# Transformer block with three mixing branches, sigmoid-gated merge and feed-forward layer

A Trainium2 kernel in raw Bass, and a series of changes to it. Each change is traced through the code, then its result is given.

The kernel streams weight chunks through four `raw` slots, and splits each into a high part `wh` and a low part `wl` in two slots, so that each product is formed by three matmuls in `three`. The attention phase runs 96 units as a software pipeline: PE writes scores into banks 0 and 1, transposed probabilities into banks 2 and 3 and head outputs into banks 4 and 5, while the vector engine, Activation and GPSIMD do the softmax steps. Between units PE also computes 24 gate logits in banks 6 and 7, which Activation copies to `gl_out` and the sync queue stores to `gate_dram`. A merge loop then reads the logits back, applies the sigmoid, multiplies by the branch products and sums three branches into `mrg`, before the output product and the feed-forward layer. Every order between engines comes from counted semaphores such as `s_max`, `w_used`, `w_lo_dve`, `gl_copied`, `d_free` and `d_acc`.

## The inputs

The reference program's inputs, by name, type and shape:

~~~text
x: float32 [1, 512, 1024]
rel_bias: float32 [32, 16]
norm_mix_pre: float32 [1, 1024]
norm_mix_post: float32 [1, 1024]
norm_ffn_pre: float32 [1, 1024]
norm_ffn_post: float32 [1, 1024]
w_in: float32 [1, 1024, 7464]
nsa_pe_k: float32 [1, 32, 64]
nsa_pe_v: float32 [1, 32, 64]
nsa_cmp_k_w1: float32 [1, 2048, 64]
nsa_cmp_k_w2: float32 [1, 64, 64]
nsa_cmp_v_w1: float32 [1, 2048, 64]
nsa_cmp_v_w2: float32 [1, 64, 64]
gla_gate_w2: float32 [1, 16, 256]
gla_gate_b: float32 [1, 256]
gla_norm: float32 [1, 128]
w_branch_a: float32 [1, 512, 1024]
w_branch_b: float32 [1, 512, 1024]
w_branch_c: float32 [1, 512, 1024]
w_out: float32 [1, 1024, 1024]
w_ffn_in: float32 [1, 1024, 5632]
w_ffn_out: float32 [1, 2816, 1024]
~~~

## The kernel

This version passes the check below. Parts that the changes do not touch are left out, as marked.

~~~python
from contextlib import ExitStack
import numpy as np
import concourse.bass as bass
from concourse import mybir
F32 = mybir.dt.float32
F32R = mybir.dt.float32r
BF16 = mybir.dt.bfloat16
U16 = mybir.dt.uint16
U8 = mybir.dt.uint8
ALU = mybir.AluOpType
ACT = mybir.ActivationFunctionType
AX = mybir.AxisListType
P = 128
SEQ, D = 512, 1024
NT = SEQ // P
KD = D // P
HID = 2816
NF = HID // P
EPS = 1e-6
MASKED = -1e30
CHUNK = 1024
RAW_SLOTS, SPLIT_SLOTS = 4, 2
A_Q, A_KC, A_VC, A_KS, A_VS, A_KW, A_VW, A_G = 0, 512, 640, 768, 896, 1024, 1152, 1280
B_Q, B_K, B_V, B_R, B_LR = 1304, 1560, 1816, 2328, 2840
C_Q, C_K, C_V, M_G = 2856, 3368, 3880, 4392
STRAIGHT = ([("agl", 0), ("bq", 0), ("bq", 1), ("bk", 0), ("bk", 1)]
# ... lines 27 to 30 left out
C_MERGE = len(STRAIGHT)
N_GATES = 3 * KD
C_GATE = C_MERGE
C_BR = C_GATE + N_GATES
C_OUT = C_BR + N_GATES // 2
C_FIN = C_OUT + 8
C_FOUT = C_FIN + 2 * NF
N_CHUNKS = C_FOUT + NF
WIDTH = {"agl": KD * 64}
FIRST_MOBA = STRAIGHT.index(("cq", 0))
CMP_BACK = FIRST_MOBA + 4
# ... lines 42 to 45 left out
SBUF_BASE = 16512
KX_PARTS = [(odd, g) for odd in range(2) for g in range(2)]
LEVELS = [64, 32, 16, 8, 4, 2, 1]
def single_bank_chunks():
    index = {}
    for c, (kind, j) in enumerate(STRAIGHT):
        if kind not in ("bv", "br", "nv", "cv"):
            index[c] = len(index)
    return index
SINGLE = single_bank_chunks()
TM_USE = {"bv": 0, "br": 1, "ot": 2, "nv": 3, "cv": 4}
AUX = (["gates", "z0", "z1", "bT0", "bT1"] + [f"lv{l}_{t}" for l in range(8) for t in range(NT)]
       + ["kd0", "kd1", "o0", "s0", "o1", "s1", "o2", "s2", "o3", "cmp"])
AUX_AT = {name: i for i, name in enumerate(AUX)}
TILE_ORDER = (3, 0, 2, 1)
NSA_UNITS = [(br, 4 * g + p, i) for p in range(4) for g in range(2) for i in TILE_ORDER for br in ("s", "w")]
MOBA_UNITS = [("m", h, i) for h in range(8) for i in TILE_ORDER]
UNITS = NSA_UNITS + MOBA_UNITS
N_NSA = len(NSA_UNITS)
T_LAG, PV_LAG = 6, 8
DVE_BIAS = 9
STEPS = len(UNITS) + PV_LAG + 2
UNITS_PER_GATE = len(UNITS) // N_GATES
assert UNITS_PER_GATE * N_GATES == len(UNITS) and UNITS_PER_GATE == 4
def program(nc, wpack, small_d, rows_d, onehot_d, mask_d, x_d, out_d):
    ctx = ExitStack()
    with ctx:
        def sem(name):
            return ctx.enter_context(nc.semaphore(name))
        bank = [ctx.enter_context(nc.psum_tensor(f"bank{i}", [P, 512], F32)) for i in range(8)]
        def at(kib, name, shape, dt=F32):
            return nc.alloc_sbuf_tensor_at(name, shape, dt, offset=int(SBUF_BASE + kib * 1024))
        hh = at(0, "h_hi", [P, KD, SEQ], F32R)
        hl = at(16, "h_lo", [P, KD, SEQ], F32R)
        raw = at(32, "w_raw", [P, RAW_SLOTS, CHUNK])
        wh = at(48, "w_hi", [P, SPLIT_SLOTS, CHUNK], F32R)
# ... lines 82 to 95 left out
        cmpb = at(108, "cmpb", [P, NT, 8, 32])
        gl_out = at(108, "gl_out", [P, 2, SEQ])
        gl_in = at(128, "gl_in", [P, 4, SEQ])
        gate_dram = nc.dram_tensor("gate_logits", (N_GATES, P, SEQ), F32, kind="Internal").ap()
# ... lines 100 to 139 left out
        ocl = at(148, "oc_lo", [P, 4, SEQ], F32R)
        meh = at(156, "me_hi", [P, KD, SEQ], F32R)
        mel = at(172, "me_lo", [P, KD, SEQ], F32R)
        sig = at(188, "sig", [P, 2, SEQ])
        mrg = at(192, "mrg", [P, 2, SEQ])
# ... lines 145 to 167 left out
        sq_act, ms_ready, rstd_ready, xn_ready = sem("sq_act"), sem("ms_ready"), sem("rstd_ready"), sem("xn_ready")
        xn_act = sem("xn_act")
        xT_full, h_hi, h_lo = sem("xT_full"), sem("h_hi"), sem("h_lo")
        s_free = [sem("s_free4"), sem("s_free5")]
        s_hi = sem("s_hi")
        tm_done = sem("tm_done")
        tm_free = [sem(f"tm_free{t}") for t in range(NT)]
        aux_done = sem("aux_done")
        aux_free = [sem("aux_free6"), sem("aux_free7")]
        gate_ready, pe_col = sem("gate_ready"), sem("pe_col")
        softplus, ls_ready = sem("softplus"), sem("ls_ready")
        e_ready, ex_ready, z_ready = sem("e_ready"), sem("ex_ready"), sem("z_ready")
        kd_ready, o_sq, o_ms, o_rstd = sem("kd_ready"), sem("o_sq"), sem("o_ms"), sem("o_rstd")
        ot_hi = sem("ot_hi")
        ot_full = sem("ot_full")
        hid_u, hid_e, hid_ready, cmp_ready = sem("hid_u"), sem("hid_e"), sem("hid_ready"), sem("cmp_ready")
        cs_raw, cs_copied = sem("cs_raw"), sem("cs_copied")
        cs_full, cs_sub, cs_exp, cs_prob, cs_tr, cs_T = (sem("cs_full"), sem("cs_sub"), sem("cs_exp"),
                                                         sem("cs_prob"), sem("cs_tr"), sem("cs_T"))
        bias_ready, s_full, s_max, s_exp = sem("bias_ready"), sem("s_full"), sem("s_max"), sem("s_exp")
        s_rcp, s_prob, t_full, pv_done = sem("s_rcp"), sem("s_prob"), sem("t_full"), sem("pv_done")
        t_out = [sem("t_out_act"), sem("t_out_dve")]
        head_hi, head_lo = sem("head_hi"), sem("head_lo")
        gl_copied, p_full = sem("gl_copied"), sem("p_full")
        gl_stored = [sem("gl_stored0"), sem("gl_stored1")]
        gl_read = [sem(f"gl_read{i}") for i in range(4)]
        d_sig, d_free, d_acc, d_mh, d_ml = sem("d_sig"), sem("d_free"), sem("d_acc"), sem("d_mh"), sem("d_ml")
        y_full, y_sq, y_ms, y_rstd, x1_ready = sem("y_full"), sem("y_sq"), sem("y_ms"), sem("y_rstd"), sem("x1_ready")
        x_sq, x_ms, x_rstd, n_ready, n_T = sem("x_sq"), sem("x_ms"), sem("x_rstd"), sem("n_ready"), sem("n_T")
        n_hi, n_lo = sem("n_hi"), sem("n_lo")
        f_sig, f_free, a_hi, a_lo = sem("f_sig"), sem("f_free"), sem("a_hi"), sem("a_lo")
        z_full, z_sq, z_ms, z_rstd, out_ready = (sem("z_full"), sem("z_sq"), sem("z_ms"), sem("z_rstd"),
                                                 sem("out_ready"))
        pe_rows = sem("pe_rows")
        block = ctx.enter_context(nc.Block())
        def landed(eng, slot, turn):
            eng.wait_ge(w_in[slot], 16 * (turn + 1))
        def lo_split(eng, c):
            if c < C_MERGE:
                eng.wait_ge(w_lo_pool, c + 1)
            else:
                eng.wait_ge(w_lo_dve, c + 1 - C_MERGE)
        def single_out(eng, c):
            eng.wait_ge(s_free[SINGLE[c] % 2], SINGLE[c] // 2 + 1)
        def tile_done(eng, c, group, t):
            if t < NT - 1:
                eng.wait_ge(tm_done, 3 * group + t + 1)
            else:
                eng.wait_ge(w_used, c + 1)
        def y_tile_done(eng, t):
            if t < NT - 1:
                eng.wait_ge(y_full, t + 1)
            else:
                eng.wait_ge(w_used, C_OUT + 8)
        def aux_full(eng, name):
            eng.wait_ge(aux_done, AUX_AT[name] + 1)
        def aux_out(eng, name):
            eng.wait_ge(aux_free[AUX_AT[name] % 2], AUX_AT[name] // 2 + 1)
        def aux_bank(name):
            return bank[6 + AUX_AT[name] % 2]
        def kx_part(kx, ps, kv, odd, g):
            return (kx[64 * odd:64 * odd + 64, kv, :, 32 * g:32 * g + 32],
                    ps[64 * g:64 * g + 64, :].rearrange("p (n l o) -> p l n o", l=8, o=2)[:, :, :, odd])
        def pe_cols(kv):
            at_ = (S_PEK, S_PEV)[kv]
            return small[:, at_:at_ + 32].rearrange("p (l c) -> p l c", c=4)
        def input_bank(k):
            return bank[(k + 4) % 8]
        def single_bank(c):
            return bank[4 + SINGLE[c] % 2]
        def slot_of(kind, j=0):
            return STRAIGHT.index((kind, j))
        def qkv(u):
            br, h, i = UNITS[u]
            if br == "m":
                b, p = 64 * (h % 2), h // 2
                return (cqh[b:b + 64, p], cql[b:b + 64, p], kmh[b:b + 64, p], kml[b:b + 64, p],
                        cv[:, :, 64 * h:64 * h + 64])
            g, p, s = h // 4, h % 4, 0 if br == "s" else 1
            b = 64 * g
            return (aqh[b:b + 64, p], aql[b:b + 64, p], akh[b:b + 64, s], akl[b:b + 64, s],
                    av[:, :, 128 * s + 64 * g:128 * s + 64 * g + 64])
        def head_of(u):
            if u < N_NSA:
                return u // 8, u % 8 == 0, u % 8 == 7
            return 8 + (u - N_NSA) // 4, u % 4 == 0, u % 4 == 3
        def full_bias(eng, n):
            h = bias_head(n)
            eng.tensor_copy(fullb[:, n % 2, 0:256], band[:, h, 0:1].broadcast_to([P, 256])).then_inc(bias_ready, 1)
            eng.tensor_copy(fullb[:, n % 2, 256:512], band[:, h, :]).then_inc(bias_ready, 1)
        def score_bank(u):
            return bank[u % 2]
        def gate_bank(f):
            return bank[6 + f % 2]
        def bias_head(n):
            return UNITS[8 * n][1] if n < 8 else n
        def output_bank(n):
            b = 64 * (n % 2)
            return bank[4 + n % 2][b:b + 64, :]
        def head_rows(n):
            hi_, lo_ = (oah, oal) if n < 8 else (och, ocl)
            b, p = 64 * (n % 2), n % 8 // 2
            return hi_[b:b + 64, p, :], lo_[b:b + 64, p, :]
        def level_view(ap, s):
            return ap.rearrange("p (n u s) -> p n u s", u=2, s=s)
        def transposed_hi(sa, t):
            for half in range(2):
                sa.wait_ge(n_T, 2 * t + half + 1)
                sa.activation(hh[:, 4 * half:4 * half + 4, P * t:P * t + P],
                              bank[4 * half + t][:, :].rearrange("p (k c) -> p k c", k=4),
                              ACT.Copy).then_inc(n_hi, 1)
        def attention_act(sa, hi):
            for u in range(STEPS):
                if u < len(UNITS):
                    n = P * (UNITS[u][2] + 1)
                    sa.wait_ge(s_max, u + 1)
                    sa.activation(sc[:, u % 8, 0:n], sc[:, u % 8, 0:n], ACT.Exp, bias=ast[:, u % 8, 0:1],
                                  scale=-1.0, accum_out=ast[:, u % 8, 1:2]).then_inc(s_exp, 1)
                v = u - T_LAG
                if 0 <= v < len(UNITS) and v % 2 == 0:
                    n = P * (UNITS[v][2] + 1)
                    sa.wait_ge(t_full, v + 1)
                    if v >= 3:
                        sa.wait_ge(pv_done, v - 2)
                    sa.activation(pT[v % 3][:, 0:n], bank[2][:, 0:n], ACT.Copy).then_inc(t_out[0], 1)
                v = u - PV_LAG - 1
                if 0 <= v < len(UNITS) and head_of(v)[2]:
                    n = head_of(v)[0]
                    sa.wait_ge(pv_done, v + 1)
                    sa.activation(head_rows(n)[0], output_bank(n), ACT.Copy).then_inc(head_hi, 1)
                if u % 4 == 1 and 0 <= u // 4 - 1 < N_GATES:
                    f = u // 4 - 1
                    sa.wait_ge(w_used, C_GATE + f + 1)
                    if f >= 2:
                        sa.wait_ge(gl_stored[f % 2], 16 * (f // 2))
                    sa.activation(gl_out[:, f % 2, :], gate_bank(f)[:, :], ACT.Copy).then_inc(gl_copied, 1)
                    hi(C_GATE + f + 2)
        def transposed_lo(ve, t):
            for half in range(2):
                ve.wait_ge(n_hi, 2 * t + half + 1)
                ve.tensor_tensor(hl[:, 4 * half:4 * half + 4, P * t:P * t + P],
                                 bank[4 * half + t][:, :].rearrange("p (k c) -> p k c", k=4),
                                 hh[:, 4 * half:4 * half + 4, P * t:P * t + P].bitcast(F32),
                                 ALU.subtract).then_inc(n_lo, 1)
        def compressed_scores(ve, link):
            for t in range(NT):
                ve.wait_ge(cs_full, t // 2 + 1)
                ins = ve.tensor_tensor(pcs[:, 8 * t:8 * t + 8, :], bank[6 + t // 2][:, 256 * (t % 2):256 * (t % 2) + 256]
                                       .rearrange("p (h n) -> p h n", h=8), cmpb[:, t, :, :], ALU.add)
                link(ins)
            link(ve.tensor_reduce(cst[:, 0, :], pcs[:, :, :], AX.X, ALU.max))
            link(ve.tensor_scalar(cst[:, 0, :], cst[:, 0, :], -1e29, None, ALU.max))
            ve.tensor_tensor(pcs[:, :, :], pcs[:, :, :], cst[:, 0, :].unsqueeze(2).broadcast_to([P, 32, 32]),
                             ALU.subtract).then_inc(cs_sub, 1)
            ve.wait_ge(cs_exp, 1)
            link(ve.tensor_reduce(cst[:, 1, :], pcs[:, :, :], AX.X, ALU.add))
            link(ve.tensor_scalar(cst[:, 1, :], cst[:, 1, :], 1e-20, None, ALU.max))
            link(ve.reciprocal(cst[:, 2, :], cst[:, 1, :]))
# ... lines 326 to 331 left out
        def attention_dve(ve, link, lo):
            for u in range(STEPS):
                if u < len(UNITS):
# ... lines 335 to 341 left out
                    ve.tensor_tensor_reduce(sc[:, u % 8, 0:n], score_bank(u)[:, 0:n], fullb[:, k % 2, 512 - n:512],
                                            -1.0, 3e38, ALU.add, ALU.min, ast[:, u % 8, 0:1]).then_inc(s_max, 1)
                    if first and DVE_BIAS <= k + 1 < 16:
                        ve.wait_ge(s_max, u)
                        full_bias(ve, k + 1)
                v = u - 2
# ... lines 348 to 350 left out
                    if br == "m":
                        ve.reciprocal(ast[:, v % 8, 2:3], ast[:, v % 8, 1:2]).then_inc(s_rcp, 1)
                    else:
                        g = 3 * h + (1 if br == "s" else 2)
                        link(ve.reciprocal(ast[:, v % 8, 3:4], ast[:, v % 8, 1:2]))
                        ve.tensor_tensor(ast[:, v % 8, 2:3], ast[:, v % 8, 3:4], gate[:, i, g:g + 1],
                                         ALU.mult).then_inc(s_rcp, 1)
                v = u - T_LAG
                if 0 <= v < len(UNITS) and v % 2 == 1:
                    n = P * (UNITS[v][2] + 1)
                    ve.wait_ge(t_full, v + 1)
                    if v >= 3:
                        ve.wait_ge(pv_done, v - 2)
                    ve.tensor_copy(pT[v % 3][:, 0:n], bank[3][:, 0:n]).then_inc(t_out[1], 1)
                    if v == len(UNITS) - 1:
                        ve.wait_ge(t_out[0], len(UNITS) // 2)
                        ve.engine_nop().then_inc(d_free, 2)
                v = u - PV_LAG - 2
                if 0 <= v < len(UNITS) and head_of(v)[2]:
                    n = head_of(v)[0]
                    hi_, lo_ = head_rows(n)
                    ve.wait_ge(head_hi, n + 1)
                    ve.tensor_tensor(lo_, output_bank(n), hi_.bitcast(F32), ALU.subtract).then_inc(head_lo, 1)
                if u % 4 == 2 and 0 <= u // 4 - 1 < N_GATES:
                    lo(C_GATE + u // 4 + 1)
        def compressed_scores_pe(te, three):
            te.wait_ge(cmp_ready, 8)
            single_out(te, slot_of("aq", 3))
            single_out(te, slot_of("aq", 2))
            for g in range(2):
                r = slice(64 * g, 64 * g + 64)
                for p in range(4):
                    last = three(bank[6 + g][:, :], ckh[r, P * p:P * p + P], ckl[r, P * p:P * p + P], aqh[r, p, :],
                                 aql[r, p, :], p == 0, p == 3)
                last.then_inc(cs_raw, 1)
        def compressed_to_queries(te):
            for t in range(NT):
                te.wait_ge(cs_copied, 2)
                for g in range(2):
                    last = te.transpose(bank[6 + t // 2][:, 256 * (t % 2) + P * g:256 * (t % 2) + P * g + P],
                                        csT[:, g, P * t:P * t + P], ident[:, :])
                if t % 2 == 1:
                    last.then_inc(cs_full, 1)
        def compressed_transposes(te):
            te.wait_ge(cs_prob, 1)
            for k in range(2):
                for t in range(2 * k, 2 * k + 2):
                    for g in range(2):
                        last = te.transpose(bank[6 + k][:, (2 * (t % 2) + g) * P:(2 * (t % 2) + g) * P + P],
                                            pcs[:, 8 * t + 4 * g:8 * t + 4 * g + 4, :].rearrange("p h n -> p (h n)"),
                                            ident[:, :])
                last.then_inc(cs_tr, 1)
        def attention_pe(te, mm, three):
            for t in range(NT):
                te.wait_ge(tm_free[t], 5)
            for u in range(STEPS):
                if u < len(UNITS):
                    br, h, i = UNITS[u]
                    qh, ql, kh, kl, _ = qkv(u)
                    n, cols = P * (i + 1), slice(P * i, P * i + P)
                    if u >= 2:
                        te.wait_ge(s_max, u - 1)
                    three(score_bank(u)[:, 0:n], qh[:, cols], ql[:, cols], kh[:, 0:n], kl[:, 0:n], True,
                          True).then_inc(s_full, 1)
                v = u - T_LAG
                if 0 <= v < len(UNITS):
                    te.wait_ge(s_prob, v + 1)
                    if v >= 2:
                        te.wait_ge(t_out[v % 2], v // 2)
                    for j in range(UNITS[v][2] + 1):
                        last = te.transpose(bank[2 + v % 2][:, P * j:P * j + P], sc[:, v % 8, P * j:P * j + P],
                                            ident[:, :])
                    last.then_inc(t_full, 1)
                v = u - PV_LAG
                if 0 <= v < len(UNITS):
                    br, h, i = UNITS[v]
                    values = qkv(v)[4]
                    n, first, _ = head_of(v)
                    if v == 0:
                        single_out(te, slot_of("ck", 3))
                        single_out(te, slot_of("ck", 2))
                    if first and n >= 2:
                        te.wait_ge(head_lo, n - 1)
                    te.wait_ge(t_out[v % 2], v // 2 + 1)
                    out = output_bank(n)[:, P * i:P * i + P]
                    for j in range(i + 1):
                        last = mm(out, values[:, j, :], pT[v % 3][:, P * j:P * j + P], start=j == 0 and br != "w",
                                  stop=j == i and br == "m", skip_group_check=True)
                    if br == "w":
                        g, r = h // 4, 32 * (h % 4)
                        last = mm(out, cvv[r:r + 32, g, :], pcT[r:r + 32, i, g * P:g * P + P], start=False, stop=True,
                                  skip_group_check=True)
                    last.then_inc(pv_done, 1)
                if u < len(UNITS):
                    f, r = divmod(u, UNITS_PER_GATE)
                    c = C_GATE + f
                    if r == 0:
                        te.wait_ge(w_hi, c + 1)
                        lo_split(te, c)
                        if f == 0:
                            te.wait_ge(cs_T, 2)
                        if f >= 2:
                            te.wait_ge(gl_copied, f - 1)
                    for k in (2 * r, 2 * r + 1):
                        last = three(gate_bank(f)[:, :], wh[:, c % 2, k * P:k * P + P], wl[:, c % 2, k * P:k * P + P],
                                     hh[:, k, :], hl[:, k, :], k == 0, k == KD - 1)
                    if r == UNITS_PER_GATE - 1:
                        last.then_inc(w_used, 1)
        @block.sync
        def _(sp):
            sp.dma_start(small[:, :], small_d[:, :]).then_inc(small_in, 16)
            for t in range(NT):
                sp.dma_start(xs[:, t, :], x_d[t * P:(t + 1) * P, :]).then_inc(x_in[t], 16)
            def fetch(c):
                if c >= RAW_SLOTS:
                    sp.wait_ge(w_hi, c - RAW_SLOTS + 1)
                    lo_split(sp, c - RAW_SLOTS)
                sp.dma_start(raw[:, c % RAW_SLOTS, :], wpack[c, :, :]).then_inc(w_in[c % RAW_SLOTS], 16)
            def load_logits(f):
                if f >= 4:
                    sp.wait_ge(d_sig, f - 3)
                sp.dma_start(gl_in[:, f % 4, :], gate_dram[f, :, :]).then_inc(gl_read[f % 4], 16)
            for c in range(C_GATE + RAW_SLOTS):
                fetch(c)
            for f in range(N_GATES):
                fetch(C_GATE + f + RAW_SLOTS)
                sp.wait_ge(gl_copied, f + 1)
                sp.dma_start(gate_dram[f, :, :], gl_out[:, f % 2, :]).then_inc(gl_stored[f % 2], 16)
            first = C_BR + RAW_SLOTS
            for stored_half in gl_stored:
                sp.wait_ge(stored_half, 16 * N_GATES // 2)
            sp.wait_ge(s_max, len(UNITS))
            for f in range(4):
                load_logits(f)
            sp.dma_start(xr[:, :, :], x_d.rearrange("(t p) d -> p t d", p=P)).then_inc(xr_in, 16)
            sp.dma_start(wpost[:, :], rows_d[0, :, :]).then_inc(posts_in, 16)
            sp.dma_start(wfpre[:, :], rows_d[1, :, :]).then_inc(posts_in, 16)
            for j in range(N_GATES // 2):
                if first + j < C_OUT:
                    fetch(first + j)
                elif first + j < C_OUT + RAW_SLOTS:
                    fetch(first + j)
                for f in (2 * j + 4, 2 * j + 5):
                    if f < N_GATES:
                        load_logits(f)
            first = C_OUT + RAW_SLOTS
            with sp.Fori(0, (N_CHUNKS - first) // RAW_SLOTS) as i:
                for j in range(RAW_SLOTS):
                    c = first + j
                    sp.wait_ge(w_lo_dve, i * RAW_SLOTS + (c - RAW_SLOTS + 1 - C_MERGE))
                    sp.dma_start(raw[:, c % RAW_SLOTS, :],
                                 wpack[bass.ds(i * RAW_SLOTS + c, 1), :, :].rearrange("o p n -> (o p) n")
                                 ).then_inc(w_in[c % RAW_SLOTS], 16)
            for c in range(first + (N_CHUNKS - first) // RAW_SLOTS * RAW_SLOTS, N_CHUNKS):
                fetch(c)
            sp.dma_start(wfpost[:, :], rows_d[2, :, :]).then_inc(wfpost_in, 16)
            for t in range(NT):
                sp.wait_ge(out_ready, t + 1)
                sp.dma_start(out_d[0, t * P:(t + 1) * P, :], x1[:, t, :]).then_inc(stored, 16)
            sp.wait_ge(stored, 16 * NT)
        @block.gpsimd
        def _(pool):
# ... lines 513 to 526 left out
            pool.tensor_tensor(stat[:, 4:8], stat[:, 0:4], minus_half[:, 0:4], ALU.pow).then_inc(rstd_ready, 1)
            def lo(c):
                s, b = c % RAW_SLOTS, c % SPLIT_SLOTS
                n = WIDTH.get(STRAIGHT[c][0], CHUNK)
                landed(pool, s, c // RAW_SLOTS)
                pool.wait_ge(w_hi, c + 1)
                pool.tensor_tensor(wl[:, b, 0:n], raw[:, s, 0:n], wh[:, b, 0:n].bitcast(F32),
                                   ALU.subtract).then_inc(w_lo_pool, 1)
            def scale(u):
                n = P * (UNITS[u][2] + 1)
                pool.wait_ge(s_rcp, u + 1)
                pool.wait_ge(s_exp, u + 1)
                pool.tensor_tensor(sc[:, u % 8, 0:n], sc[:, u % 8, 0:n],
                                   ast[:, u % 8, 2:3].broadcast_to([P, n]), ALU.mult).then_inc(s_prob, 1)
            lo(0)
            lo(1)
            for c in range(C_MERGE):
                if c + 2 < C_MERGE:
                    lo(c + 2)
                k = c - slot_of("w1k")
                if 0 <= k < NT:
# ... lines 548 to 553 left out
            for u in range(len(UNITS)):
                scale(u)
                n, _, last = head_of(u)
                if last and n + 2 < DVE_BIAS:
                    full_bias(pool, n + 2)
            def y_power(t):
                pool.wait_ge(y_ms, t + 1)
                pool.tensor_tensor(stat[:, 8 + t:9 + t], stat[:, 4 + t:5 + t], minus_half[:, 0:1],
                                   ALU.pow).then_inc(y_rstd, 1)
            def x_power(t):
                pool.wait_ge(x_ms, t + 1)
                pool.tensor_tensor(stat[:, 24 + t:25 + t], stat[:, 20 + t:21 + t], minus_half[:, 0:1],
                                   ALU.pow).then_inc(x_rstd, 1)
# ... lines 567 to 578 left out
        def _(sa):
            sa.dma_start(onehot[:, :].bitcast(U16), onehot_d[:, :]).then_inc(onehot_in, 16)
            sa.dma_start(lmask[:, :, :], mask_d[:, :, :]).then_inc(mask_in, 16)
            def hi(c):
                s, b = c % RAW_SLOTS, c % SPLIT_SLOTS
                n = WIDTH.get(STRAIGHT[c][0], CHUNK) if c < C_MERGE else CHUNK
                landed(sa, s, c // RAW_SLOTS)
                if c >= SPLIT_SLOTS:
                    sa.wait_ge(w_used, c - SPLIT_SLOTS + 1)
                sa.activation(wh[:, b, 0:n], raw[:, s, 0:n], ACT.Copy).then_inc(w_hi, 1)
# ... lines 589 to 610 left out
            hi(1)
            for k in range(KD):
                sa.wait_ge(xT_full, k + 1)
                sa.activation(hh[:, k, :], input_bank(k)[:, :], ACT.Copy,
                              scale=small[:, S_PRE + k:S_PRE + k + 1]).then_inc(h_hi, 1)
            def prep_exp(l):
                sa.wait_ge(e_ready, 2 * l + 2)
                sa.activation(zz[:, l % 2, :], zz[:, l % 2, :], ACT.Exp).then_inc(ex_ready, 1)
            for c in range(C_MERGE):
# ... lines 620 to 643 left out
                elif kind == "ck":
                    sa.activation(kmh[:, j, :], ps[:, :], ACT.Copy).then_inc(s_hi, 1)
                elif kind == "bv" and j == 3:
                    for t in range(NT):
                        tile_done(sa, c, 0, t)
                        sa.activation(gv[:, t, :], bank[t][:, :], ACT.Copy).then_inc(tm_free[t], 1)
                elif kind == "br" and j == 3:
                    for t in range(NT):
                        tile_done(sa, c, 1, t)
                        sa.activation(gr[:, t, :], bank[t][:, :], ACT.Silu).then_inc(tm_free[t], 1)
                elif kind == "nv" and j == 1:
                    for t in range(NT):
                        tile_done(sa, c, 2, t)
                        sa.activation(av[:, t, :], bank[t][:, 0:256], ACT.Copy).then_inc(tm_free[t], 1)
                elif kind == "cv" and j == 3:
                    for t in range(NT):
                        tile_done(sa, c, 3, t)
# ... lines 661 to 708 left out
                if c == CMP_BACK:
                    for k in range(2):
                        sa.wait_ge(cs_tr, k + 1)
                        sa.activation(pcT[:, 2 * k:2 * k + 2, :].rearrange("p a b -> p (a b)"), bank[6 + k][:, :],
                                      ACT.Copy).then_inc(cs_T, 1)
            attention_act(sa, hi)
            for s in range(N_GATES):
                n, b = divmod(s, 3)
                sa.wait_ge(gl_read[s % 4], 16 * (s // 4 + 1))
                if s >= 2:
                    sa.wait_ge(d_free, s + 1)
                sa.activation(sig[:, s % 2, :], gl_in[:, s % 4, :], ACT.Sigmoid).then_inc(d_sig, 1)
                if s % 2 == 0 and s > 0:
                    hi(C_BR + s // 2 + 1)
                if b == 2:
                    sa.wait_ge(d_acc, 2 * n + 2)
                    sa.activation(meh[:, n, :], mrg[:, n % 2, :], ACT.Copy).then_inc(d_mh, 1)
            hi(C_OUT + 1)
# ... lines 727 to 735 left out
            def x_squares(t):
                if t > 0:
                    sa.wait_ge(x_sq, t)
                sa.wait_ge(x1_ready, t + 1)
                sa.activation(junk_x[:, :], x1[:, t, :], ACT.Square,
                              accum_out=stat[:, 28 + t:29 + t]).then_inc(x_sq, 1)
# ... lines 742 to 765 left out
            def act_hi(k):
                sa.wait_ge(f_free, k + 3)
                if k >= 2:
                    sa.wait_ge(w_used, C_FOUT + k - 1)
                sa.activation(ash[:, k % 2, :], act[:, k, :], ACT.Copy).then_inc(a_hi, 1)
# ... lines 771 to 793 left out
        def _(ve):
            chain = [0]
            def link(ins):
                chain[0] += 1
                ins.then_inc(dchain, 1)
                ve.wait_ge(dchain, chain[0])
# ... lines 800 to 816 left out
            for t in (0, 2, 3):
                ve.tensor_scalar(xs[:, t, :], xs[:, t, :], stat[:, 4 + t:5 + t], None, ALU.mult).then_inc(xn_ready, 1)
            for k in range(KD):
                ve.wait_ge(h_hi, k + 1)
                ve.scalar_tensor_tensor(out=hl[:, k, :], in0=input_bank(k)[:, :], scalar=small[:, S_PRE + k:S_PRE + k + 1],
                                        in1=hh[:, k, :].bitcast(F32), op0=ALU.mult,
                                        op1=ALU.subtract).then_inc(h_lo, 1)
            def lo(c):
                b = c % SPLIT_SLOTS
                ve.wait_ge(w_hi, c + 1)
                ve.tensor_tensor(wl[:, b, :], raw[:, c % RAW_SLOTS, :], wh[:, b, :].bitcast(F32),
                                 ALU.subtract).then_inc(w_lo_dve, 1)
# ... lines 829 to 853 left out
            def gla_pick(l):
                for t in range(NT):
                    aux_full(ve, f"lv{l}_{t}")
                    if l == 0 and t == 0:
                        ve.wait_ge(mask_in, 16)
                        ve.wait_ge(const_ready, 3)
# ... lines 860 to 864 left out
            for c in range(C_MERGE):
# ... lines 866 to 980 left out
                        hi_, lo_ = [m[64 * g:64 * g + 64, :].rearrange("r (p c) -> r p c", p=4)[:, :, 0:32]
                                    for m in (ckh, ckl)]
                        ve.wait_ge(const_ready, 5)
                        link(ve.tensor_copy(hi_, src))
                        link(ve.tensor_tensor(lo_, src, hi_.bitcast(F32), ALU.subtract))
                        for r in range(4):
                            ins = ve.tensor_copy(cvv[32 * r:32 * r + 32, g, :], ps_c[32 * g:32 * g + 32, 64:128])
                            ins.then_inc(cmp_ready, 1)
                if c == FIRST_MOBA:
                    compressed_scores(ve, link)
                if c + 2 >= C_MERGE:
                    lo(c + 2)
            attention_dve(ve, link, lo)
            for s in range(N_GATES):
                n, b = divmod(s, 3)
                m = mrg[:, n % 2, :]
                if s % 2 == 0 and s > 0:
                    lo(C_BR + s // 2 + 1)
                ve.wait_ge(d_sig, s + 1)
                if s % 2 == 0:
                    ve.wait_ge(p_full, s // 2 + 1)
                else:
                    ve.wait_ge(w_used, C_BR + s // 2 + 1)
                if b > 0 and 2 * n + b - 1 > 0:
                    ve.wait_ge(d_acc, 2 * n + b - 1)
                if b == 0 and n >= 2:
                    ve.wait_ge(d_ml, n - 1)
                ve.tensor_tensor(m if b == 0 else prod[:, :], sig[:, s % 2, :], bank[s % 4][:, :],
                                 ALU.mult).then_inc(d_free, 1)
                if b > 0:
                    ve.wait_ge(d_free, s + 3)
                    ve.tensor_tensor(m, m, prod[:, :], ALU.add).then_inc(d_acc, 1)
                if b == 2:
                    ve.wait_ge(d_mh, n + 1)
                    ve.tensor_tensor(mel[:, n, :], m, meh[:, n, :].bitcast(F32), ALU.subtract).then_inc(d_ml, 1)
            lo(C_OUT + 1)
            for m in range(7):
                lo(C_OUT + m + 2)
            def y_mean(t):
                ve.wait_ge(y_sq, 2 * t + 2)
                link(ve.tensor_tensor(stat[:, t:t + 1], stat[:, 48 + 2 * t:49 + 2 * t],
                                      stat[:, 49 + 2 * t:50 + 2 * t], ALU.add))
                ve.tensor_scalar(stat[:, 4 + t:5 + t], stat[:, t:t + 1], 1.0 / D, EPS, ALU.mult,
                                 ALU.add).then_inc(y_ms, 1)
            ve.wait_ge(xr_in, 16)
            ve.wait_ge(posts_in, 32)
            def residual(t):
                ve.wait_ge(y_rstd, t + 1)
                for half in range(2):
                    ins = ve.scalar_tensor_tensor(out=x1[:, t, 512 * half:512 * half + 512],
                                                  in0=bank[4 * (1 - half) + t][:, :], scalar=stat[:, 8 + t:9 + t],
                                                  in1=wpost[:, 512 * half:512 * half + 512], op0=ALU.mult,
                                                  op1=ALU.mult)
                link(ins)
                ve.tensor_tensor(x1[:, t, :], x1[:, t, :], xr[:, t, :], ALU.add).then_inc(x1_ready, 1)
            def x_mean(t):
                ve.wait_ge(x_sq, t + 1)
                ve.tensor_scalar(stat[:, 20 + t:21 + t], stat[:, 28 + t:29 + t], 1.0 / D, EPS, ALU.mult,
                                 ALU.add).then_inc(x_ms, 1)
            def normalised(t):
                ve.wait_ge(x_rstd, t + 1)
                ve.wait_ge(x1_ready, t + 1)
                ve.scalar_tensor_tensor(out=xn[:, t % 2, :], in0=x1[:, t, :], scalar=stat[:, 24 + t:25 + t],
                                        in1=wfpre[:, :], op0=ALU.mult, op1=ALU.mult).then_inc(n_ready, 1)
# ... lines 1045 to 1060 left out
            x_mean(3)
            lo(C_OUT + 9)
            normalised(3)
            transposed_lo(ve, 2)
# ... lines 1065 to 1078 left out
            def act_lo(k):
                ve.wait_ge(a_hi, k + 1)
                ve.tensor_tensor(asl[:, k % 2, :], act[:, k, :], ash[:, k % 2, :].bitcast(F32),
                                 ALU.subtract).then_inc(a_lo, 1)
            for k in range(4):
                act_lo(k)
                if k >= 2:
                    lo(C_FOUT + k)
            with ve.Fori(0, 4) as i:
                for k in range(4, 8):
# ... lines 1089 to 1095 left out
            for k in range(20, NF):
                act_lo(k)
                lo(C_FOUT + k)
            def z_mean(t):
                ve.wait_ge(z_sq, 2 * t + 2)
# ... lines 1101 to 1117 left out
        def _(te):
            mm = nc.tensor.matmul
            rows_done = [0]
            def other_rows(ins):
                rows_done[0] += 1
                ins.then_inc(pe_rows, 1)
                te.wait_ge(pe_rows, rows_done[0])
            def three(out, lh, ll, rh, rl, start, stop):
                mm(out, ll, rh, start=start, stop=False, skip_group_check=True)
                mm(out, lh, rl, start=False, stop=False, skip_group_check=True)
                return mm(out, lh, rh, start=False, stop=stop, skip_group_check=True)
            def feature_major(out, b, nk=KD, xh=hh, xl=hl, at_=0):
                for k in range(nk):
                    cols = slice(at_ + k * P, at_ + k * P + P)
                    last = three(out, wh[:, b, cols], wl[:, b, cols], xh[:, k, :], xl[:, k, :],
                                 k == 0, k == nk - 1)
                return last
# ... lines 1135 to 1154 left out
            te.wait_ge(table_out, 10)
            for k in range(KD):
                for t in range(NT):
                    last = te.transpose(input_bank(k)[:, t * P:t * P + P], xs[:, t, k * P:k * P + P], ident[:, :])
# ... lines 1159 to 1180 left out
            def token_major(c):
# ... lines 1182 to 1184 left out
                for t in range(NT):
# ... lines 1186 to 1188 left out
                    for k in range(nk):
                        cols = slice(k * width, k * width + width)
                        last = three(bank[t][:, 0:width], hh[:, nk * j + k, t * P:t * P + P],
                                     hl[:, nk * j + k, t * P:t * P + P], wh[:, b, cols], wl[:, b, cols],
                                     j == 0 and k == 0, j == n_j - 1 and k == nk - 1)
                    if j == n_j - 1 and t < NT - 1:
                        last.then_inc(tm_done, 1)
                return last
            def chunk(c):
# ... lines 1198 to 1205 left out
                if kind == "agl":
                    for k in range(KD):
                        te.wait_ge(h_lo, k + 1)
                        last = three(single_bank(c)[0:64, :], wh[:, b, 64 * k:64 * k + 64],
                                     wl[:, b, 64 * k:64 * k + 64], hh[:, k, :], hl[:, k, :], k == 0, k == KD - 1)
                elif kind in ("bv", "br", "nv", "cv"):
                    last = token_major(c)
# ... lines 1213 to 1312 left out
            branch = [(oah, oal), (obh, obl), (och, ocl)]
            for s in range(N_GATES):
                c, part = C_BR + s // 2, s % 2
                if part == 0:
# ... lines 1317 to 1324 left out
                feature_major(bank[s % 4][:, :], c % 2, nk=4, xh=xh, xl=xl,
                              at_=512 * part).then_inc(p_full if part == 0 else w_used, 1)
            for m in range(8):
                c = C_OUT + m
                half, q = m // 4, m % 4
                te.wait_ge(d_ml, 2 * q + 2)
                te.wait_ge(w_hi, c + 1)
                lo_split(te, c)
                if m == 4:
                    te.wait_ge(d_free, 26)
                for t in range(NT):
                    for k in range(2):
                        kk = 2 * q + k
                        cols = slice(512 * k, 512 * k + 512)
                        last = three(bank[4 * (1 - half) + t][:, :], meh[:, kk, t * P:t * P + P],
                                     mel[:, kk, t * P:t * P + P], wh[:, c % 2, cols], wl[:, c % 2, cols],
                                     q == 0 and k == 0, q == 3 and k == 1)
                    if m == 7 and t < NT - 1:
                        last.then_inc(y_full, 1)
                last.then_inc(w_used, 1)
# ... lines 1345 to 1401 left out
def bucket_of(distance):
    n = np.maximum(distance, 1).astype(np.float32)
    large = 16 + (np.log(n / np.float32(16)) / np.float32(np.log(8.0)) * 16).astype(np.int32)
    return np.where(distance < 16, distance, np.minimum(large, 31))
# ... lines 1406 to 1413 left out
def level_masks():
    j, i = np.arange(P)[:, None], np.arange(P)[None, :]
    masks = [(i // (2 * s) == j // (2 * s)) & (j // s % 2 == 0) & (i // s % 2 == 1) for s in LEVELS] + [i == j]
    return np.ascontiguousarray(np.stack(masks, 1).astype(np.uint16))
def pack_weights(a):
    w, out = a["w_in"][0], []
    packed = np.zeros((N_CHUNKS, P, CHUNK), np.float32)
    def tiles(m):
        k, n = m.shape
        return m.reshape(k // P, P, n).transpose(1, 0, 2).reshape(P, k // P * n)
    cols = {"bq": (B_Q, P), "bk": (B_K, P), "kc": (A_KC, P), "vc": (A_VC, P), "ks": (A_KS, P), "kw": (A_KW, P),
            "cq": (C_Q, P), "ck": (C_K, P), }
    for kind, j in STRAIGHT:
# ... lines 1427 to 1440 left out
        else:
            m = a["nsa_cmp_k_w1" if kind == "w1k" else "nsa_cmp_v_w1"][0]
            out.append(tiles(m))
    for n in range(KD):
        for b in range(3):
            out.append(tiles(w[:, M_G + D * b + P * n:M_G + D * b + P * n + P]))
    products = []
    for n in range(KD):
        for b, name in enumerate(("w_branch_a", "w_branch_b", "w_branch_c")):
            rows = a[name][0][:, P * n:P * n + P]
# ... lines 1451 to 1466 left out
def pack_small(a):
# ... lines 1468 to 1477 left out
    s[0:64, S_CV2:S_CV2 + 64] = a["nsa_cmp_v_w2"][0]
    s[:, S_PRE:S_PRE + KD] = a["norm_mix_pre"][0].reshape(KD, P).T
    return s
def kernel(**inputs):
# ... lines 1482 to 1490 left out
    args = [nc.dram_tensor(n, v.shape, mybir.dt.from_np(v.dtype), kind="ExternalInput").ap()
            for n, v in arrays.items()]
    args.append(nc.dram_tensor("x_out", (1, SEQ, D), F32, kind="ExternalOutput").ap())
# ... lines 1494 to 1496 left out
~~~

## The check

Each version is built for the chip and then run in the instruction-level simulator with its race detector on. The run must end, and the outputs must be finite and agree with the reference within bounds. A version can fail by a data race (a PSUM bank conflict among them), a semaphore race, a deadlock, NaN or inf, wrong values, a read of memory that it has not written, or a refusal by the build. The simulator fills memory that was never written with NaN and refuses most reads of bytes that still belong to an earlier tile.

## Change 1, to the kernel above

~~~diff
--- before.py
+++ after.py
@@ -451,7 +451,7 @@
                             te.wait_ge(cs_T, 2)
                         if f >= 2:
                             te.wait_ge(gl_copied, f - 1)
-                    for k in (2 * r, 2 * r + 1):
+                    for k in range(KD) if r == UNITS_PER_GATE - 1 else ():
                         last = three(gate_bank(f)[:, :], wh[:, c % 2, k * P:k * P + P], wl[:, c % 2, k * P:k * P + P],
                                      hh[:, k, :], hl[:, k, :], k == 0, k == KD - 1)
                     if r == UNITS_PER_GATE - 1:
~~~

The change issues all `KD` steps of a gate's logit product in the last of its four units, where before each unit issued two. Two things are to be checked: whether the waits taken at `r == 0` still cover every read of `wh` and `wl` and every write of `gate_bank(f)`, and whether `w_used` still rises once per gate, after the step that closes the accumulation.

`te.wait_ge(w_hi, c + 1)` and `lo_split(te, c)` run in unit `4f`; the eight calls of `three` for gate `f` run in unit `4f + 3`, later on the same PE queue. Slot `c % 2` of `wh` is refilled by `hi(c + 2)`, which waits for `w_used` at `c + 1`. The matching `lo(c + 2)` waits for `w_hi` at `c + 3`, so it follows that refill. Both slots therefore keep their contents until gate `f` is done. `gate_bank(f)` was last read by the copy of gate `f - 2`, and `gl_copied` at `f - 1` counts exactly the copies of gates 0 to `f - 2`. For gates 0 and 1, `cs_T` at 2 covers Activation's reads of banks 6 and 7.

`range(KD)` gives `k` from 0 to 7, so `k == 0` opens the sum and `k == KD - 1` closes it. `last.then_inc(w_used, 1)` stands under `r == UNITS_PER_GATE - 1`, right after step 7. It fires once per gate, 24 times in 96 units, and Activation awaits it in step `4f + 5`.

Verdict: it passes the check.

Result: the version passed the check.

## Change 2, to the kernel above

~~~diff
--- before.py
+++ after.py
@@ -188,8 +188,7 @@
         s_rcp, s_prob, t_full, pv_done = sem("s_rcp"), sem("s_prob"), sem("t_full"), sem("pv_done")
         t_out = [sem("t_out_act"), sem("t_out_dve")]
         head_hi, head_lo = sem("head_hi"), sem("head_lo")
-        gl_copied, p_full = sem("gl_copied"), sem("p_full")
-        gl_stored = [sem("gl_stored0"), sem("gl_stored1")]
+        gl_copied, gl_stored, p_full = sem("gl_copied"), sem("gl_stored"), sem("p_full")
         gl_read = [sem(f"gl_read{i}") for i in range(4)]
         d_sig, d_free, d_acc, d_mh, d_ml = sem("d_sig"), sem("d_free"), sem("d_acc"), sem("d_mh"), sem("d_ml")
         y_full, y_sq, y_ms, y_rstd, x1_ready = sem("y_full"), sem("y_sq"), sem("y_ms"), sem("y_rstd"), sem("x1_ready")
@@ -299,7 +298,7 @@
                     f = u // 4 - 1
                     sa.wait_ge(w_used, C_GATE + f + 1)
                     if f >= 2:
-                        sa.wait_ge(gl_stored[f % 2], 16 * (f // 2))
+                        sa.wait_ge(gl_stored, 16 * (f - 1))
                     sa.activation(gl_out[:, f % 2, :], gate_bank(f)[:, :], ACT.Copy).then_inc(gl_copied, 1)
                     hi(C_GATE + f + 2)
         def transposed_lo(ve, t):
@@ -475,10 +474,9 @@
             for f in range(N_GATES):
                 fetch(C_GATE + f + RAW_SLOTS)
                 sp.wait_ge(gl_copied, f + 1)
-                sp.dma_start(gate_dram[f, :, :], gl_out[:, f % 2, :]).then_inc(gl_stored[f % 2], 16)
+                sp.dma_start(gate_dram[f, :, :], gl_out[:, f % 2, :]).then_inc(gl_stored, 16)
             first = C_BR + RAW_SLOTS
-            for stored_half in gl_stored:
-                sp.wait_ge(stored_half, 16 * N_GATES // 2)
+            sp.wait_ge(gl_stored, 16 * N_GATES)
             sp.wait_ge(s_max, len(UNITS))
             for f in range(4):
                 load_logits(f)
@@ -1001,14 +999,12 @@
                     ve.wait_ge(p_full, s // 2 + 1)
                 else:
                     ve.wait_ge(w_used, C_BR + s // 2 + 1)
-                if b > 0 and 2 * n + b - 1 > 0:
-                    ve.wait_ge(d_acc, 2 * n + b - 1)
-                if b == 0 and n >= 2:
-                    ve.wait_ge(d_ml, n - 1)
                 ve.tensor_tensor(m if b == 0 else prod[:, :], sig[:, s % 2, :], bank[s % 4][:, :],
                                  ALU.mult).then_inc(d_free, 1)
                 if b > 0:
                     ve.wait_ge(d_free, s + 3)
+                    if b == 2:
+                        ve.wait_ge(d_acc, 2 * n + 1)
                     ve.tensor_tensor(m, m, prod[:, :], ALU.add).then_inc(d_acc, 1)
                 if b == 2:
                     ve.wait_ge(d_mh, n + 1)
~~~

The change counts all stores of gate logits on one `gl_stored`, and replaces the merge loop's `d_acc` and `d_ml` waits before the multiply with a `d_acc` wait before the second add. Two things are to be checked: whether `gl_stored` at `16 * (f - 1)` proves that store `f - 2` has finished reading `gl_out`, and whether each multiply overwrites `prod` or `mrg` only after their earlier readers are done.

Store `f` is issued once `gl_copied` reaches `f + 1`, and SP does not wait for store `f - 1` in between. Activation makes copy 1 in step 9 and reaches copy 2 in step 13, so stores 0 and 1 can both be in flight when copy 2 waits for `gl_stored` at 16. The Trainium skill, page "DMA: Bandwidth & Descriptors", states that a DMA's 16 counts come from engines that finish independently, and that two DMAs sharing a semaphore can fill each other's count. Counts from store 1 can thus complete the 16 while store 0 still reads `gl_out` slot 0. The wait does not prove store 0 finished, and copy 2 overwrites that slot.

The merge loop loses a guard too. The add at `s = 1` reads `prod` and the multiply at `s = 2` writes it, after printed waits on `w_hi`, `d_sig` and `p_full`, none of which counts that add; the new `d_acc` wait stands behind that multiply. This loop follows `attention_dve`, so the store count, already wrong in attention step 13, is met first.

Verdict: it fails with a semaphore race.

Result: the version failed with a semaphore race.

~~~text
SemaphoreRace: Activation (I-1354) waits for semaphore $182 gl_stored >= 16, which can be met by SP (I-257) (incremented it to 16) and also by SP (I-262) (incremented it to 32): on hardware the wait may pass after either.
~~~

## Change 3, on top of change 1

~~~diff
--- before.py
+++ after.py
@@ -371,8 +371,6 @@
                     hi_, lo_ = head_rows(n)
                     ve.wait_ge(head_hi, n + 1)
                     ve.tensor_tensor(lo_, output_bank(n), hi_.bitcast(F32), ALU.subtract).then_inc(head_lo, 1)
-                if u % 4 == 2 and 0 <= u // 4 - 1 < N_GATES:
-                    lo(C_GATE + u // 4 + 1)
         def compressed_scores_pe(te, three):
             te.wait_ge(cmp_ready, 8)
             single_out(te, slot_of("aq", 3))
@@ -408,8 +406,10 @@
                     br, h, i = UNITS[u]
                     qh, ql, kh, kl, _ = qkv(u)
                     n, cols = P * (i + 1), slice(P * i, P * i + P)
-                    if u >= 2:
-                        te.wait_ge(s_max, u - 1)
+                    if u == 2:
+                        te.wait_ge(cs_T, 2)
+                    if u >= 4:
+                        te.wait_ge(s_max, u - 3)
                     three(score_bank(u)[:, 0:n], qh[:, cols], ql[:, cols], kh[:, 0:n], kl[:, 0:n], True,
                           True).then_inc(s_full, 1)
                 v = u - T_LAG
~~~

The change drops the `lo` call from `attention_dve`, and has the score matmul of unit `u` wait for `s_max` at `u - 3` instead of `u - 1`, with a `cs_T` wait at unit 2. Two things are to be checked: whether `score_bank(u)` has been read for unit `u - 2` before it is rewritten, and whether `w_lo_dve` reaches every count that `lo_split` awaits.

`score_bank(u)` is `bank[u % 2]`, so units 0 and 2 share bank 0. Unit 0 has `i = 3`: PE writes 512 columns, and `ve.tensor_tensor_reduce` reads them and raises `s_max` to 1. Unit 2 has `i = 0` and writes the first 128 columns after `te.wait_ge(cs_T, 2)` alone. PE already passed that count in unit 0, at `f == 0`, and `cs_T` rises before `attention_act`, from reads of banks 6 and 7. The `lo_split` of gate 0 needs only a `lo` issued ahead of `attention_dve`. Nothing puts unit 0's read before unit 2's write. By the Trainium skill, page "PSUM — Partial Sum Buffer", a PE write and a vector read on one bank and quadrant at once collide.

`w_lo_dve` stands at 2 when `attention_dve` starts, from `lo(C_MERGE)` and `lo(C_MERGE + 1)`. The removed call is the only printed `lo` there, while gate 2 awaits 3 in unit 8. PE would block on this second fault, but six units after the conflict on bank 0.

Verdict: it fails with a data race.

Result: the version failed with a data race.

~~~text
PsumBankConflict: PSUM bank conflict (core 0): DVE READ(bank0) and the earlier PE WRITE(bank0) both use PSUM bank 0, partitions 0-31, and nothing orders them: the earlier instruction is PE instruction #1653 and engine DVE is only synchronized with PE instructions through #1647. Two engines may not access one 2048-byte PSUM bank within the same 32-partition quadrant at the same time, reads included and whether or not their bytes overlap (here partitions 0-127 on PE and 0-127 on DVE): the bank is one single-ported RAM per partition and the hardware does not arbitrate. On trn2 the NEFF runs to completion and NRT reports TRAINIUM_NC_ERROR_TYPE_PSUM_COLLISION (NRT_EXEC_COMPLETED_WITH_ERR, code 1004), a colliding read can return corrupted data and a colliding Activation or DVE write is mostly dropped; measured for every pairing of a PE write, an Activation read or write and a DVE read or write in one block, clean across quadrants and across banks. Order the two with a semaphore wait, or put them on different banks. (neuron-cc's scheduler fences such pairs, in a pass concourse does not run; Tile serializes the accesses to each PSUM bank.)
[cut]
~~~

## Change 4, to the kernel above

~~~diff
--- before.py
+++ after.py
@@ -371,8 +371,6 @@
                     hi_, lo_ = head_rows(n)
                     ve.wait_ge(head_hi, n + 1)
                     ve.tensor_tensor(lo_, output_bank(n), hi_.bitcast(F32), ALU.subtract).then_inc(head_lo, 1)
-                if u % 4 == 2 and 0 <= u // 4 - 1 < N_GATES:
-                    lo(C_GATE + u // 4 + 1)
         def compressed_scores_pe(te, three):
             te.wait_ge(cmp_ready, 8)
             single_out(te, slot_of("aq", 3))
@@ -408,8 +406,10 @@
                     br, h, i = UNITS[u]
                     qh, ql, kh, kl, _ = qkv(u)
                     n, cols = P * (i + 1), slice(P * i, P * i + P)
-                    if u >= 2:
-                        te.wait_ge(s_max, u - 1)
+                    if u == 2:
+                        te.wait_ge(cs_T, 2)
+                    if u >= 4:
+                        te.wait_ge(s_max, u - 3)
                     three(score_bank(u)[:, 0:n], qh[:, cols], ql[:, cols], kh[:, 0:n], kl[:, 0:n], True,
                           True).then_inc(s_full, 1)
                 v = u - T_LAG
~~~

The change removes the `lo` call at the end of the `attention_dve` loop body, and loosens the score matmul's `s_max` wait by two units, adding a `cs_T` wait at unit 2. Two things are to be checked: whether each gate chunk's `wl` is still written and counted in `w_lo_dve`, and whether the `s_max` wait still protects the two banks of `score_bank` from being overwritten before they are read.

Before `attention_dve`, the loop over `range(C_MERGE)` calls `lo(c + 2)` for its last two values of `c`, which brings `w_lo_dve` to 2 and fills `wl` for gates 0 and 1. The removed call was the only printed `lo` inside `attention_dve`. In unit 8 PE awaits 3 for gate 2, having raised `t_full` to 3. The vector engine awaits `t_full` at 4 in step 9, ahead of the merge loop's `lo` calls. The two engines would hold each other there.

The banks fail earlier. Each unit's reduce raises `s_max` by one, and units 0 and 2 both use `bank[0]`. Unit 2 is below `u >= 4`, so it takes no `s_max` wait, and its `cs_T` wait at 2 was already met in unit 0 at `f == 0`. PE can write unit 2's 128 columns while the vector engine reads unit 0's 512. The Trainium skill, page "PSUM — Partial Sum Buffer", calls such an overlap on one bank and quadrant a collision, and the new scores replace ones not yet read.

Verdict: it fails with a data race.

Result: the version failed with a data race.

~~~text
PsumBankConflict: PSUM bank conflict (core 0): DVE READ(bank0) and the earlier PE WRITE(bank0) both use PSUM bank 0, partitions 0-31, and nothing orders them: the earlier instruction is PE instruction #1665 and engine DVE is only synchronized with PE instructions through #1647. Two engines may not access one 2048-byte PSUM bank within the same 32-partition quadrant at the same time, reads included and whether or not their bytes overlap (here partitions 0-127 on PE and 0-127 on DVE): the bank is one single-ported RAM per partition and the hardware does not arbitrate. On trn2 the NEFF runs to completion and NRT reports TRAINIUM_NC_ERROR_TYPE_PSUM_COLLISION (NRT_EXEC_COMPLETED_WITH_ERR, code 1004), a colliding read can return corrupted data and a colliding Activation or DVE write is mostly dropped; measured for every pairing of a PE write, an Activation read or write and a DVE read or write in one block, clean across quadrants and across banks. Order the two with a semaphore wait, or put them on different banks. (neuron-cc's scheduler fences such pairs, in a pass concourse does not run; Tile serializes the accesses to each PSUM bank.)
[cut]
~~~
